# Two-layer encoder: short convolution, dilated ALiBi attention, convolutional FFNs, RMSNorm

A Trainium2 kernel in Tile, and a series of changes to it. Each change is traced through the code, then its result is given.

The kernel keeps the residual `x` and the gain-scaled activations `h` in SBUF, transposed, with features on partitions and 256 tokens along the free dimension. Each fp32 operand of a large matmul is split into a high and a low float32r part, and the products high by high, high by low and low by high are accumulated in a one-bank PSUM tile. Most weights stream by DMA into the `raw` slots, ScalarE and VectorE split them into the `w2` slots, and TensorE consumes them; the RMS factor `rr` is applied after the matmul. Attention takes the softmax of three dilation groups jointly, as one row of 512 scores per query, and a queue of tasks mixes this work with the projection matmuls. Dependencies tracked per tile and the slot counts of each tag order the engines.

## The reference

~~~python
import math
import jax, jax.numpy as jnp
from jax import lax
import numpy as np
D_MODEL = 2048
BATCH = 1
SEQ = 256
DEPTH = 2
N_MIXERS = 2
N_HEADS = 16
HEAD_DIM = D_MODEL // N_HEADS
DILATED_GROUPS = ((128, 1), (512, 4), (2048, 16))
N_GROUPS = len(DILATED_GROUPS)
D_FF = 5632
CONV_W = 3
NORM_EPS = 1e-5
ALIBI_MAX = 8.0
NEG_INF = -1e30
kernel_name = "hybrid_shortconv_dilated_alibi_encoder"
def alibi_slopes(n_heads):
    return jnp.asarray(2.0 ** (-ALIBI_MAX * np.arange(1, n_heads + 1) / n_heads), dtype=jnp.float32)
def rmsnorm(x, g):
    xf = x.astype(jnp.float32)
    y = xf * lax.rsqrt(jnp.mean(xf * xf, axis=-1, keepdims=True) + NORM_EPS)
    return (y * g.astype(jnp.float32)).astype(x.dtype)
def dwconv3(u, w, b):
    up = jnp.pad(u, ((0, 0), (1, 1), (0, 0)))
    return up[:, :-2] * w[0] + up[:, 1:-1] * w[1] + up[:, 2:] * w[2] + b
def short_conv_mixer(h, w_in, conv_w, conv_b, w_out):
    z = h @ w_in
    u, gate_b, gate_c = jnp.split(z, 3, axis=-1)
    y = gate_b * dwconv3(gate_c * u, conv_w, conv_b)
    return y @ w_out
def to_strided(x, d):
    B, S = x.shape[:2]
    rest = x.shape[2:]
    y = x.reshape((B, S // d, d) + rest)
    y = jnp.swapaxes(y, 1, 2)
    return y.reshape((B * d, S // d) + rest)
def from_strided(y, d, B):
    N, L = y.shape[:2]
    rest = y.shape[2:]
    z = y.reshape((B, d, L) + rest)
    z = jnp.swapaxes(z, 1, 2)
    return z.reshape((B, L * d) + rest)
def banded_attention(q, k, v, slopes, dil, half):
    N, L, H, Dh = q.shape
    blk = half
    nb = -(-L // blk)
    Lp = nb * blk
    qb = jnp.pad(q, ((0, 0), (0, Lp - L), (0, 0), (0, 0))).reshape(N, nb, blk, H, Dh)
    kp = jnp.pad(k, ((0, 0), (blk, Lp - L + blk), (0, 0), (0, 0))).reshape(N, nb + 2, blk, H, Dh)
    vp = jnp.pad(v, ((0, 0), (blk, Lp - L + blk), (0, 0), (0, 0))).reshape(N, nb + 2, blk, H, Dh)
    kw = jnp.concatenate([kp[:, :-2], kp[:, 1:-1], kp[:, 2:]], axis=2)
    vw = jnp.concatenate([vp[:, :-2], vp[:, 1:-1], vp[:, 2:]], axis=2)
    qi = jnp.arange(Lp).reshape(nb, blk)
    kj = jnp.arange(nb)[:, None] * blk + jnp.arange(3 * blk)[None, :] - blk
    delta = jnp.abs(kj[:, None, :] - qi[:, :, None])
    valid = (delta <= half) & ((kj >= 0) & (kj < L))[:, None, :]
    s = jnp.einsum('nbqhd,nbkhd->nbhqk', qb, kw).astype(jnp.float32) * (Dh ** -0.5)
    bias = -slopes[None, :, None, None] * (dil * delta).astype(jnp.float32)[:, None, :, :]
    s = jnp.where(valid[:, None, :, :][None], s + bias[None], NEG_INF)
    m = jnp.max(s, axis=-1, keepdims=True)
    p = jnp.exp(s - m)
    den = jnp.sum(p, axis=-1)
    o = jnp.einsum('nbhqk,nbkhd->nbqhd', p, vw.astype(jnp.float32))
    den_t = jnp.swapaxes(den, 2, 3)
    o = o / den_t[..., None]
    lse = jnp.swapaxes(m[..., 0], 2, 3) + jnp.log(den_t)
    return o.reshape(N, Lp, H, Dh)[:, :L], lse.reshape(N, Lp, H)[:, :L]
def dilated_attention_mixer(h, w_qkv, w_out):
    B, S, D = h.shape
    qkv = (h @ w_qkv).reshape(B, S, N_GROUPS, 3, N_HEADS, HEAD_DIM)
    slopes = alibi_slopes(N_HEADS)
    outs, lses = [], []
    for g, (window, dil) in enumerate(DILATED_GROUPS):
        half = (window // 2) // dil
        q = to_strided(qkv[:, :, g, 0], dil)
        k = to_strided(qkv[:, :, g, 1], dil)
        v = to_strided(qkv[:, :, g, 2], dil)
        o, lse = banded_attention(q, k, v, slopes, dil, half)
        outs.append(from_strided(o, dil, B))
        lses.append(from_strided(lse, dil, B))
    wts = jax.nn.softmax(jnp.stack(lses, axis=0), axis=0)
    o = jnp.sum(wts[..., None] * jnp.stack(outs, axis=0), axis=0)
    return o.reshape(B, S, D).astype(h.dtype) @ w_out
def conv_ffn(h, w_up, conv_w, conv_b, w_down):
    u = dwconv3(h @ w_up, conv_w, conv_b)
    a, b = jnp.split(u, 2, axis=-1)
    return (jax.nn.silu(a) * b) @ w_down
def setup_inputs(seed: int = 0) -> dict:
    key = jax.random.key(seed)
    ks = jax.random.split(key, 16)
    D, F = D_MODEL, D_FF
    n_a = (DEPTH + N_MIXERS - 1) // N_MIXERS
    n_b = DEPTH // N_MIXERS
    nrm = lambda k, shape, s: jax.random.normal(k, shape, jnp.float32) * s
    return {
        "x": nrm(ks[0], (BATCH, SEQ, D), 1.0),
        "mix_norm_g": 1.0 + nrm(ks[1], (DEPTH, D), 0.02),
        "ffn_norm_g": 1.0 + nrm(ks[2], (DEPTH, D), 0.02),
        "final_norm_g": 1.0 + nrm(ks[3], (D,), 0.02),
        "sc_w_in": nrm(ks[4], (n_a, D, 3 * D), D ** -0.5),
        "sc_conv_w": nrm(ks[5], (n_a, CONV_W, D), CONV_W ** -0.5),
        "sc_conv_b": nrm(ks[6], (n_a, D), 0.01),
        "sc_w_out": nrm(ks[7], (n_a, D, D), D ** -0.5),
        "attn_w_qkv": nrm(ks[8], (n_b, D, N_GROUPS * 3 * N_HEADS * HEAD_DIM), D ** -0.5),
        "attn_w_out": nrm(ks[9], (n_b, N_HEADS * HEAD_DIM, D), (N_HEADS * HEAD_DIM) ** -0.5),
        "ffn_w_up": nrm(ks[10], (DEPTH, D, 2 * F), D ** -0.5),
        "ffn_conv_w": nrm(ks[11], (DEPTH, CONV_W, 2 * F), CONV_W ** -0.5),
        "ffn_conv_b": nrm(ks[12], (DEPTH, 2 * F), 0.01),
        "ffn_w_down": nrm(ks[13], (DEPTH, F, D), F ** -0.5),
    }
def reference(x, mix_norm_g, ffn_norm_g, final_norm_g, sc_w_in, sc_conv_w, sc_conv_b, sc_w_out,
              attn_w_qkv, attn_w_out, ffn_w_up, ffn_conv_w, ffn_conv_b, ffn_w_down):
    for i in range(DEPTH):
        h = rmsnorm(x, mix_norm_g[i])
        j = i // N_MIXERS
        if i % N_MIXERS == 0:
            x = x + short_conv_mixer(h, sc_w_in[j], sc_conv_w[j], sc_conv_b[j], sc_w_out[j])
        else:
            x = x + dilated_attention_mixer(h, attn_w_qkv[j], attn_w_out[j])
        h = rmsnorm(x, ffn_norm_g[i])
        x = x + conv_ffn(h, ffn_w_up[i], ffn_conv_w[i], ffn_conv_b[i], ffn_w_down[i])
    return rmsnorm(x, final_norm_g)
_drawn_inputs = setup_inputs
def setup_inputs(seed=0):
    import zlib
    import numpy as np
    out = dict(_drawn_inputs(seed))
    spreads = {}
    factors = {'ffn_norm_g': 3.462, 'final_norm_g': 2.944, 'sc_conv_b': 6.7, 'ffn_conv_b': 7.172}
    for name, (base, spread) in spreads.items():
        noise = np.random.default_rng([zlib.crc32(name.encode()), seed]).standard_normal(out[name].shape)
        drawn = base * np.exp(spread * noise) if base else spread * noise
        out[name] = __import__('jax').numpy.asarray(drawn.astype(out[name].dtype))
    for name, factor in factors.items():
        out[name] = (out[name] * factor).astype(out[name].dtype)
    return out
~~~

## The kernel

This version passes the check below.

~~~python
from collections import deque
from contextlib import ExitStack
import numpy as np
import concourse.bass as bass
import concourse.tile as tile
from concourse import mybir
from concourse._compat import with_exitstack
F32 = mybir.dt.float32
F32R = mybir.dt.float32r
AF = mybir.ActivationFunctionType
ALU = mybir.AluOpType
AX = mybir.AxisListType
P = 128
T = 256
D = 2048
KT = D // P
FF = 5632
NF = FF // P
CH = 11
NCH = NF // CH
H = 16
G = 3
EPS = 1e-5
ALIBI_MAX = 8.0
SLOPES = [float(v) for v in (2.0 ** (-ALIBI_MAX * np.arange(1, H + 1) / H)).astype(np.float32)]
RAW = 4
QSCALE = float(P) ** -0.5
@with_exitstack
def encoder_kernel(ctx: ExitStack, tc: tile.TileContext, xT, gs, scw, fcw, dist, w_first, w_in, w_so, w_v, w_qk, w_ao, w_up, w_dn, out):
    nc = tc.nc
    pe, dve, act = nc.tensor, nc.vector, nc.scalar
    cp = ctx.enter_context(tc.tile_pool(name="const", bufs=1))
    wp = ctx.enter_context(tc.tile_pool(name="weights", bufs=1))
    tp = ctx.enter_context(tc.tile_pool(name="temps", bufs=2))
    pp = ctx.enter_context(tc.tile_pool(name="psum", bufs=4, space=bass.MemoryType.PSUM))
    x = cp.tile([P, KT, T], F32, name="x")
    h = cp.tile([P, KT, 2 * T], F32R, name="h")
    g_sb = cp.tile([P, 5, KT], F32, name="g_sb")
    scw_sb = cp.tile([P, KT, 4], F32, name="scw_sb")
    fcw_sb = cp.tile([P, 2, 2 * NF, 4], F32, name="fcw_sb")
    ones = cp.tile([P, P], F32, name="ones")
    ident = cp.tile([P, P], F32, name="ident")
    acc = cp.tile([P, T], F32, name="acc")
    rr = cp.tile([P, T], F32, name="rr")
    eps = cp.tile([P, 2], F32, name="eps")
    rc = cp.tile([P, 2], F32, name="rc")
    dve.memset(ones, 1.0)
    dve.memset(eps, EPS)
    act.activation(rc, eps, AF.Sqrt)
    nc.sync.dma_start(g_sb, gs)
    nc.gpsimd.memset(ident, 0.0)
    nc.gpsimd.affine_select(
        out=ident, in_=ident, compare_op=ALU.not_equal, fill=1.0, base=0, pattern=[[-1, P]], channel_multiplier=1
    )
    def f32(ap):
        return ap.bitcast(F32)
    def split(hi, lo, src):
        ins = act.copy(hi, src)
        dve.tensor_sub(lo, src, f32(hi))
        return ins
    def load_w(src, n):
        raw = wp.tile([P, KT, P], F32, name="raw", tag="raw", bufs=RAW)
        nc.sync.dma_start(raw[:, :n, :], src)
        parts = []
        for k0 in range(0, n, 8):
            m = min(8, n - k0)
            w2 = wp.tile([P, 2, 8, P], F32R, name="w2", tag="w2", bufs=4)
            split(w2[:, 0, :m, :], w2[:, 1, :m, :], raw[:, k0 : k0 + m, :])
            parts += [(w2, k) for k in range(m)]
        return parts
    def mm1(ps, w, a, start, stop):
        pe.matmul(ps, w[:, 0, :], a, start=start, stop=False)
        return pe.matmul(ps[:, :T], w[:, 1, :], a[:, :T], start=False, stop=stop)
    def mm(ps, parts, a, ks):
        n = len(parts)
        ks = list(ks)
        while ks:
            w2 = parts[ks[0]][0]
            now = [k for k in ks if parts[k][0] is w2]
            ks = ks[len(now) :]
            for k in now:
                pe.matmul(ps, w2[:, 0, parts[k][1], :], a[:, k, :], start=k == 0, stop=False)
            for k in now:
                ins = pe.matmul(ps[:, :T], w2[:, 1, parts[k][1], :], a[:, k, :T], start=False, stop=k == n - 1)
        return ins
    def new_ps():
        return pp.tile([P, 2 * T], F32, name="ps", tag="ps", bufs=4)
    def gathered(ps, tag):
        tmp = tp.tile([P, T], F32, name="tmp", tag="tmp")
        act.copy(tmp, ps[:, T:])
        e = tp.tile([P, T], F32, name="e", tag=tag)
        dve.tensor_add(e, ps[:, :T], tmp)
        return e
    def scaled(ps, tag, r, e=None):
        g = gathered(ps, tag)
        if e is None:
            e = g
        dve.tensor_mul(e, g, r)
        return e
    def conv(c, e, w):
        act.activation(c, e, AF.Identity, bias=w[:, 3:4], scale=w[:, 1:2])
        dve.scalar_tensor_tensor(c[:, 1:], e[:, : T - 1], w[:, 0:1], c[:, 1:], op0=ALU.mult, op1=ALU.add)
        dve.scalar_tensor_tensor(c[:, : T - 1], e[:, 1:], w[:, 2:3], c[:, : T - 1], op0=ALU.mult, op1=ALU.add)
    def times_g(j, norm, halves):
        g = g_sb[:, norm, j : j + 1]
        hi, lo, s = h[:, j, :T], h[:, j, T:], x[:, j, :]
        if halves:
            hi, lo = (v.rearrange("p (i m) -> p i m", i=2) for v in (hi, lo))
            s = s.rearrange("p (m i) -> p i m", i=2)
        act.mul(hi, s, g)
        dve.scalar_tensor_tensor(lo, s, g, f32(hi), op0=ALU.mult, op1=ALU.subtract)
    def squares(j):
        if j == 0:
            act.square(acc, x[:, j, :])
        else:
            sq = tp.tile([P, T], F32, name="sq", tag="sq")
            act.square(sq, x[:, j, :])
            dve.tensor_add(acc, acc, sq)
    def ready(j, norm, halves):
        times_g(j, norm, halves)
        squares(j)
    def newton(r, v, t, whole=True):
        dve.tensor_mul(t, r, r)
        dve.tensor_mul(t, t, v)
        dve.tensor_scalar(t, t, -0.5, 1.5, op0=ALU.mult, op1=ALU.add)
        if whole:
            dve.tensor_mul(r, r, t)
    def rms():
        ps = pp.tile([P, 2 * T], F32, name="stat", tag="s", bufs=2)
        pe.matmul(ps[:, :T], ones, acc, start=True, stop=True)
        v = tp.tile([P, T], F32, name="v", tag="tmp")
        dve.tensor_scalar(v, ps[:, :T], 1.0 / D, EPS, op0=ALU.mult, op1=ALU.add)
        sd = tp.tile([P, T], F32, name="sd", tag="sq")
        act.activation(sd, v, AF.Sqrt)
        dve.reciprocal(rr, sd)
        newton(rr, v, tp.tile([P, T], F32, name="t", tag="sq"))
    def add_to_x(ps, j):
        e = gathered(ps, "e0")
        dve.tensor_add(x[:, j, :], x[:, j, :], e)
    def short_conv():
        with tc.tile_pool(name="sc", bufs=1) as sp:
            y = sp.tile([P, KT, 2 * T], F32R, name="y")
            def gate(j, es):
                u, c, b = es
                dve.tensor_mul(u, u, c)
                cv = sp.tile([P, T], F32, name="cv", tag="cv", bufs=2)
                conv(cv, u, scw_sb[:, j, :])
                dve.tensor_mul(b, b, cv)
                split(y[:, j, :T], y[:, j, T:], b)
            pss = [new_ps() for _ in range(3)]
            k0 = 0
            for n in (1, 1, 2, 2, 3, 3, 2, 1, 1):
                ks = slice(k0, k0 + n)
                nc.sync.dma_start(x[:, ks, :], xT[:, ks, :])
                raw = sp.tile([P, 3, 3 * P], F32, name="raw3", tag="raw3", bufs=3)
                nc.sync.dma_start(raw[:, :n, :], w_first[:, ks, :])
                for k in range(k0, k0 + n):
                    times_g(k, 0, False)
                w2 = sp.tile([P, 2, 3, 3 * P], F32R, name="w2s", tag="w2s", bufs=2)
                ins = split(w2[:, 0, :n, :], w2[:, 1, :n, :], raw[:, :n, :])
                for part in range(3):
                    for k in range(k0, k0 + n):
                        w = w2[:, :, k - k0, part * P : (part + 1) * P]
                        mm1(pss[part], w, h[:, k, :], k == 0, k == KT - 1)
                k0 += n
            nc.sync.dma_start(scw_sb, scw)
            for j in range(1, KT):
                es = []
                for part in range(3):
                    w = load_w(w_in[3 * j + part - 3], KT)
                    if j == 1 and part == 0:
                        first = [gathered(ps, f"e{part}") for part, ps in enumerate(pss)]
                        with tc.issue_after(ins.ins):
                            for k in range(KT):
                                squares(k)
                    ps = new_ps()
                    ins = mm(ps, w, h, range(KT))
                    if j == 1 and part == 1:
                        with tc.issue_after(ins.ins):
                            rms()
                        for e in first:
                            dve.tensor_mul(e, e, rr)
                        gate(0, first)
                        nc.sync.dma_start(fcw_sb, fcw)
                    if j == 1 and part == 0:
                        es.append(gathered(ps, "e0"))
                        continue
                    if j == 1 and part == 1:
                        dve.tensor_mul(es[0], es[0], rr)
                    es.append(scaled(ps, f"e{part}", rr))
                gate(j, es)
            for j in range(KT):
                w = load_w(w_so[j], KT)
                ps = new_ps()
                mm(ps, w, y, range(KT))
                add_to_x(ps, j)
                ready(j, 1, False)
    def last(ps, parts, a, j):
        xj = x[:, j, :]
        for k in range(CH):
            w2, i = parts[k]
            pe.matmul(ps[:, :T], w2[:, 0, i, :], a[:, k, T:], start=k == 0, stop=False)
            pe.matmul(ps[:, :T], w2[:, 1, i, :], a[:, k, :T], start=False, stop=False)
            pe.matmul(ps[:, :T], w2[:, 0, i, :], a[:, k, :T], start=False, stop=k == CH - 1)
        dve.tensor_add(xj, xj, ps[:, :T])
        if j < KT - 1:
            squares(j)
            act.mul(xj, xj, g_sb[:, 4, j : j + 1])
            return
        sq = tp.tile([P, T], F32, name="sq", tag="sq")
        act.square(sq, xj)
        st = pp.tile([P, 2 * T], F32, name="stat", tag="s", bufs=2)
        for n, src in enumerate((acc, sq)):
            for i in range(2):
                pe.matmul(
                    st[:, i : i + 1], src[:, i * P : (i + 1) * P], ones[:, 0:1], start=n == 0 and i == 0, stop=n == 1 and i == 1
                )
        dve.tensor_scalar_mul(xj, xj, g_sb[:, 4, j : j + 1])
        v = tp.tile([P, 2], F32, name="v", tag="m")
        dve.tensor_scalar(v, st[:, :2], 1.0 / D, EPS, op0=ALU.mult, op1=ALU.add)
        act.activation(rc, st[:, :2], AF.Sqrt, bias=eps[:, 0:1], scale=1.0 / D)
        dve.reciprocal(rc, rc)
        t = tp.tile([P, 2], F32, name="t", tag="den")
        newton(rc, v, t, False)
        dg = tp.tile([P, T], F32, name="dg", tag="e0")
        for i in range(2):
            dve.tensor_scalar(
                dg[:, i * P : (i + 1) * P], ident, rc[:, i : i + 1], t[:, i : i + 1], op0=ALU.mult, op1=ALU.mult
            )
        rb = pp.tile([P, 2 * T], F32, name="rb", tag="s", bufs=2)
        pe.matmul(rb[:, :T], ones, dg, start=True, stop=True)
        k0 = 0
        for n in (1, 2, 3, 4, 4, 2):
            ks = slice(k0, k0 + n)
            dve.tensor_mul(x[:, ks, :], x[:, ks, :], rb[:, :T].rearrange("p (a t) -> p a t", a=1).broadcast_to((P, n, T)))
            nc.sync.dma_start(out[:, ks, :], x[:, ks, :])
            k0 += n
    def ffn(l, nxt, halves):
        with tc.tile_pool(name=f"ff{l}", bufs=1) as sp:
            def up(c):
                a = sp.tile([P, CH, 2 * T], F32R, name="a", tag="a", bufs=2)
                for i in range(CH):
                    f = c * CH + i
                    cs = []
                    for part in range(2):
                        w = load_w(w_up[l, 2 * f + part], KT)
                        ps = new_ps()
                        mm(ps, w, h, range(KT))
                        if f == 0 and part == 0:
                            rms()
                        e = scaled(ps, f"e{part}", rr)
                        cv = sp.tile([P, T], F32, name="cv", tag=f"cv{part}", bufs=2)
                        conv(cv, e, fcw_sb[:, l, part * NF + f, :])
                        if part == 0:
                            act.activation(cv, cv, AF.Silu)
                        cs.append(cv)
                    dve.tensor_mul(cs[0], cs[0], cs[1])
                    split(a[:, i, :T], a[:, i, T:], cs[0])
                return a
            def down(c, a):
                for j in range(KT):
                    w = load_w(w_dn[l, c, j], CH)
                    ps = new_ps()
                    if c == NCH - 1 and nxt == 4:
                        last(ps, w, a, j)
                        continue
                    mm(ps, w, a, range(CH))
                    add_to_x(ps, j)
                    if c == NCH - 1:
                        ready(j, nxt, halves)
            a = up(0)
            for c in range(1, NCH):
                b = up(c)
                down(c - 1, a)
                a = b
            if nxt == 4:
                warm = tp.tile([P, 2], F32, name="warm", tag="den")
                act.activation(warm, f32(a[:, CH - 1, :2]), AF.Sqrt, bias=eps[:, 0:1], scale=0.0)
            down(NCH - 1, a)
    def attention():
        with tc.tile_pool(name="att", bufs=1) as sp:
            o = sp.tile([P, H, 2 * T], F32R, name="o")
            ds = sp.tile([P, 2, 2 * T], F32, name="ds")
            act.dma_start(ds, dist)
            rp = sp.tile([P, T], F32, name="rp")
            rq = sp.tile([P, T], F32, name="rq")
            vs = {}
            heads = {}
            tasks = deque()
            def norms():
                rms()
                dve.tensor_copy(rp.rearrange("p (i m) -> p i m", i=2), rr.rearrange("p (m i) -> p i m", i=2))
                dve.tensor_scalar_mul(rq, rp, QSCALE)
                for i in range(2):
                    ps = pp.tile([P, 2 * T], F32, name="stat", tag="s", bufs=2)
                    pe.transpose(ps[:, :P], rp[:, i * P : (i + 1) * P], ident)
                    dve.tensor_copy(rc[:, i : i + 1], ps[:, 0:1])
            def v_unit(hp, g):
                first = hp == 0 and g == 0
                if g == 0:
                    v = sp.tile([P, 2, 2, T], F32R, name="v", tag="v0", bufs=2)
                else:
                    v = sp.tile([P, 2, T], F32, name="v", tag=f"v{g}", bufs=2)
                ps = [new_ps(), new_ps()]
                for k0 in range(0, KT, 8):
                    raw = wp.tile([P, 8, T], F32, name="rawv", tag="raw", bufs=RAW)
                    nc.sync.dma_start(raw, w_v[3 * hp + g, :, k0 * T : (k0 + 8) * T])
                    for k1 in range(k0, k0 + 8, 4):
                        w2 = wp.tile([P, 4, 2, T], F32R, name="w2v", tag="w2", bufs=4)
                        split(w2[:, :, 0, :], w2[:, :, 1, :], raw[:, k1 - k0 : k1 - k0 + 4, :])
                        for k in range(k1, k1 + 4):
                            for i in range(2):
                                pe.matmul(ps[i], h[:, k, i * P : (i + 1) * P], w2[:, k - k1, :, :], start=k == 0, stop=False)
                        for k in range(k1, k1 + 4):
                            for i in range(2):
                                pe.matmul(
                                    ps[i][:, :T], h[:, k, T + i * P : T + (i + 1) * P], w2[:, k - k1, 0, :],
                                    start=False, stop=k == KT - 1,
                                )
                if first:
                    norms()
                for i in range(2):
                    tmp = tp.tile([P, T], F32, name="tmp", tag="tmp")
                    act.mul(tmp, ps[i][:, T:], rc[:, i : i + 1])
                    e = tp.tile([P, T], F32, name="e", tag="e0") if g == 0 else v[:, i, :]
                    dve.scalar_tensor_tensor(e, ps[i][:, :T], rc[:, i : i + 1], tmp, op0=ALU.mult, op1=ALU.add)
                    if g == 0:
                        split(v[:, i, 0, :], v[:, i, 1, :], e)
                vs[hp, g] = v
            def qk_unit(hd, g, part):
                w = load_w(w_qk[(hd * G + g) * 2 + part], KT)
                ps = new_ps()
                mm(ps, w, h, range(KT))
                r = rp if part else rq
                if g == 0:
                    e = scaled(ps, "e1", r)
                    t = sp.tile([P, 2 * T], F32R, name="qk", tag=f"qk{part}", bufs=2)
                    split(t[:, :T], t[:, T:], e)
                else:
                    t = sp.tile([P, T], F32, name="qkf", tag=f"qkf{part}", bufs=3)
                    scaled(ps, "e1", r, t)
                heads[hd, g, part] = t
            def mm3(out, l, lc, r, rc_, start, stop):
                lh, ll = l[:, lc], l[:, lc.start + T : lc.stop + T]
                rh, rl = r[:, rc_], r[:, rc_.start + T : rc_.stop + T]
                pe.matmul(out, lh, rh, start=start, stop=False)
                pe.matmul(out, lh, rl, start=False, stop=False)
                pe.matmul(out, ll, rh, start=False, stop=stop)
            def scores(hd, g):
                q, k = heads.pop((hd, g, 0)), heads.pop((hd, g, 1))
                if g == 0:
                    heads[hd] = [pp.tile([P, 2 * T], F32, name="s", tag="s", bufs=2) for _ in range(2)]
                for i in range(2):
                    s = heads[hd][i]
                    c = slice(i * P, (i + 1) * P)
                    if g == 0:
                        mm3(s[:, :T], q, c, k, slice(0, T), True, True)
                    else:
                        pe.matmul(s[:, T + (g - 1) * P : T + g * P], q[:, c], k[:, c], start=True, stop=True)
            def softmax(hd, i):
                s = heads[hd][i]
                b = sp.tile([P, 2 * T], F32, name="b", tag="b", bufs=2)
                dve.scalar_tensor_tensor(b, ds[:, i, :], -SLOPES[hd], s, op0=ALU.mult, op1=ALU.add)
                m = tp.tile([P, 1], F32, name="m", tag="m")
                dve.tensor_reduce(m, b, axis=AX.X, op=ALU.max, negate=True)
                den = tp.tile([P, 1], F32, name="den", tag="den")
                act.activation(b, b, AF.Exp, bias=m, accum_out=den)
                inv = tp.tile([P, 1], F32, name="inv", tag="inv")
                dve.reciprocal(inv, den)
                dve.tensor_scalar_mul(b, b, inv)
                heads[hd, "p", i] = b
            def transposes(hd, i):
                b = heads.pop((hd, "p", i))
                pt = pp.tile([P, 4, P], F32, name="pt", tag="pt", bufs=1)
                for n in range(4):
                    pe.transpose(pt[:, n, :], b[:, n * P : (n + 1) * P], ident)
                if i == 0:
                    heads[hd, "t"] = (
                        sp.tile([P, 2, 2, T], F32R, name="pT", tag="pT", bufs=1),
                        sp.tile([P, 2, T], F32, name="pF", tag="pF", bufs=1),
                    )
                t, tf = heads[hd, "t"]
                c = slice(i * P, (i + 1) * P)
                split(t[:, 0, :, c], t[:, 1, :, c], pt[:, 0:2, :])
                act.copy(tf[:, :, c], pt[:, 2:4, :])
            def pv(hd):
                t, tf = heads.pop((hd, "t"))
                c = slice((hd % 2) * P, (hd % 2 + 1) * P)
                ot = pp.tile([P, T], F32, name="ot", tag="ot", bufs=1)
                v = vs[hd // 2, 0]
                for j in range(2):
                    for vi, ti in ((0, 0), (0, 1), (1, 0)):
                        pe.matmul(ot, v[:, j, vi, c], t[:, ti, j, :], start=j == vi == ti == 0, stop=False)
                for g in (1, 2):
                    v = vs[hd // 2, g]
                    for i in range(2):
                        q = slice(i * P, (i + 1) * P)
                        pe.matmul(ot[:, q], v[:, i, c], tf[:, g - 1, q], start=False, stop=g == 2 and i == 1)
                hi, lo = (o[:, hd, z : z + T].rearrange("p (m i) -> p i m", i=2) for z in (0, T))
                src = ot.rearrange("p (i m) -> p i m", i=2)
                act.copy(hi, src)
                dve.tensor_sub(lo, src, f32(hi))
            def step(n=1):
                for _ in range(n):
                    if tasks:
                        tasks.popleft()()
            for hp in range(H // 2):
                for g in range(G):
                    v_unit(hp, g)
                    step()
                for hd in (2 * hp, 2 * hp + 1):
                    for g in range(G):
                        qk_unit(hd, g, 0)
                        step()
                        qk_unit(hd, g, 1)
                        step()
                        tasks.append(lambda hd=hd, g=g: scores(hd, g))
                    tasks.append(lambda hd=hd: (softmax(hd, 0), softmax(hd, 1)))
                    tasks.append(lambda hd=hd: transposes(hd, 0))
                    tasks.append(lambda hd=hd: transposes(hd, 1))
                    tasks.append(lambda hd=hd: pv(hd))
            first = []
            for j in range(2):
                w = load_w(w_ao[j], KT)
                ps = new_ps()
                mm(ps, w, o, range(KT - 1))
                step(3)
                first.append((ps, w))
            while tasks:
                step()
            for j in range(KT):
                if j < 2:
                    ps, w = first[j]
                    mm(ps, w, o, range(KT - 1, KT))
                else:
                    w = load_w(w_ao[j], KT)
                    ps = new_ps()
                    mm(ps, w, o, range(KT))
                add_to_x(ps, j)
                ready(j, 3, False)
    short_conv()
    ffn(0, 2, True)
    attention()
    ffn(1, 4, False)
def distances():
    big = np.float32(1e33)
    r = np.arange(P)
    out = np.full((P, 2, 2 * T), big, np.float32)
    for i in range(2):
        tq = (2 * r + i)[:, None]
        tk = np.concatenate([2 * r, 2 * r + 1])[None, :]
        d = np.abs(tq - tk)
        out[:, i, :T] = np.where(d <= 64, d, big)
        tk = (2 * r + i)[None, :]
        d = np.abs(tq - tk)
        for n, (dil, half) in enumerate(((4, 64), (16, 64))):
            out[:, i, T + n * P : T + (n + 1) * P] = np.where((d % dil == 0) & (d // dil <= half), d, big)
    return out
def kernel(x, mix_norm_g, ffn_norm_g, final_norm_g, sc_w_in, sc_conv_w, sc_conv_b, sc_w_out,
           attn_w_qkv, attn_w_out, ffn_w_up, ffn_conv_w, ffn_conv_b, ffn_w_down):
    import concourse.bacc as bacc
    from concourse.bass_utils import run_bass_kernel_spmd
    def arr(a):
        return np.asarray(a)
    def con(a):
        return np.ascontiguousarray(a)
    def tiles(w):
        w = arr(w)
        *b, k, n = w.shape
        w = w.reshape(*b, k // P, P, n // P, P)
        nb = len(b)
        w = w.transpose(*range(nb), nb + 2, nb + 1, nb, nb + 3)
        return w.reshape(*b, n // P, P, k // P * P)
    def vec(v):
        v = arr(v)
        v = v.reshape(*v.shape[:-1], v.shape[-1] // P, P)
        return np.moveaxis(v, -1, 0)
    xT = con(arr(x)[0].T.reshape(KT, P, T).transpose(1, 0, 2))
    gs = con(np.stack(
        [vec(arr(mix_norm_g)[0]), vec(arr(ffn_norm_g)[0]), vec(arr(mix_norm_g)[1]), vec(arr(ffn_norm_g)[1]), vec(final_norm_g)],
        axis=1))
    scw = con(np.concatenate([vec(arr(sc_conv_w)[0]), vec(sc_conv_b)], axis=1).transpose(0, 2, 1))
    fcw = con(np.concatenate([vec(ffn_conv_w), vec(ffn_conv_b)[:, :, None, :]], axis=2).transpose(0, 1, 3, 2))
    w_in = tiles(arr(sc_w_in)[0]).reshape(3, KT, P, KT * P)
    w_in = con(w_in[[0, 2, 1]].transpose(1, 0, 2, 3)).reshape(3 * KT, P, KT * P)
    w_first = con(w_in[:3].reshape(3, P, KT, P).transpose(1, 2, 0, 3)).reshape(P, KT, 3 * P)
    w_so = con(tiles(arr(sc_w_out)[0]))
    qkv = arr(attn_w_qkv)[0].reshape(KT, P, G, 3, H, P)
    w_qk = con(qkv[:, :, :, :2].transpose(4, 2, 3, 1, 0, 5)).reshape(H * G * 2, P, KT * P)
    w_v = con(qkv[:, :, :, 2].reshape(KT, P, G, H // 2, 2 * P).transpose(3, 2, 1, 0, 4)).reshape(H // 2 * G, P, KT * 2 * P)
    w_ao = con(tiles(arr(attn_w_out)[0]))
    w_up = tiles(ffn_w_up).reshape(2, 2, NF, P, KT * P)
    w_up = con(w_up.transpose(0, 2, 1, 3, 4)).reshape(2, 2 * NF, P, KT * P)
    w_dn = arr(ffn_w_down).reshape(2, NCH, CH, P, KT, P)
    w_dn = con(w_dn.transpose(0, 1, 4, 3, 2, 5)).reshape(2, NCH, KT, P, CH * P)
    named = dict(xT=xT, gs=gs, scw=scw, fcw=fcw, dist=distances(), w_first=w_first, w_in=w_in[3:], w_so=w_so, w_v=w_v, w_qk=w_qk,
                 w_ao=w_ao, w_up=w_up, w_dn=w_dn)
    nc = bacc.Bacc("TRN2", target_bir_lowering=False, num_devices=1)
    arrays, args = {}, {}
    for name, a in named.items():
        arrays[f"in_{name}"] = a
        args[name] = nc.dram_tensor(f"in_{name}", a.shape, mybir.dt.from_np(a.dtype), kind="ExternalInput").ap()
    args["out"] = nc.dram_tensor("out_y", (P, KT, T), F32, kind="ExternalOutput").ap()
    with tile.TileContext(nc) as tc:
        encoder_kernel(tc, **args)
    r = run_bass_kernel_spmd(nc, [arrays], core_ids=[0])
    y = np.asarray(r.results[0]["out_y"])
    return con(y.transpose(1, 0, 2).reshape(D, T).T)[None]
~~~

## The check

Each version is built for the chip and then run in the instruction-level simulator with its race detector on. The run must end, and the outputs must be finite and agree with the reference within bounds. A version can fail by a data race (a PSUM bank conflict among them), a semaphore race, a deadlock, NaN or inf, wrong values, a read of memory that it has not written, or a refusal by the build. The simulator fills memory that was never written with NaN and refuses most reads of bytes that still belong to an earlier tile. Tile gives a tile its slot at its first write; tiles of one tag take their slots in the order in which the code first writes them, while other ready work may be reordered; a deadlock over slots is found when the kernel is built.

## Change 1, to the kernel above

~~~diff
--- before.py
+++ after.py
@@ -314,16 +314,14 @@
                         for k in range(k1, k1 + 4):
                             for i in range(2):
                                 pe.matmul(
-                                    ps[i][:, :T], h[:, k, T + i * P : T + (i + 1) * P], w2[:, k - k1, 0, :],
+                                    ps[i], h[:, k, T + i * P : T + (i + 1) * P], w2[:, k - k1, 0, :],
                                     start=False, stop=k == KT - 1,
                                 )
                 if first:
                     norms()
                 for i in range(2):
-                    tmp = tp.tile([P, T], F32, name="tmp", tag="tmp")
-                    act.mul(tmp, ps[i][:, T:], rc[:, i : i + 1])
                     e = tp.tile([P, T], F32, name="e", tag="e0") if g == 0 else v[:, i, :]
-                    dve.scalar_tensor_tensor(e, ps[i][:, :T], rc[:, i : i + 1], tmp, op0=ALU.mult, op1=ALU.add)
+                    act.mul(e, ps[i], rc[:, i : i + 1])
                     if g == 0:
                         split(v[:, i, 0, :], v[:, i, 1, :], e)
                 vs[hp, g] = v
~~~

In `v_unit`, the matmuls with the low half of `h` now target all of `ps[i]`, and one `act.mul` from `ps[i]` to `e` replaces the copy through `tmp` and the fused add. Two things are to be checked: whether `e` receives the sum of the two halves of `ps[i]` scaled by `rc`, and whether `ps[i]` and `w2[:, k - k1, 0, :]` agree in column count.

`ps[i]` comes from `new_ps()`, a tile of `[P, 2 * T]`, so 512 columns. `e` is `[P, T]` for `g == 0` and `v[:, i, :]` otherwise, 256 columns either way. `act.mul(e, ps[i], rc[:, i : i + 1])` is elementwise: "ScalarE: Activation LUTs" in the Trainium skill gives each output as a function of scale times one input plus a bias. Nothing in it adds column c to column 256 + c, so `e` does not receive the sum of the halves, and 512 inputs face 256 outputs. This is a fault, but it stands after the k loops.

Inside those loops `w2` is `[P, 4, 2, T]`. The first matmul moves `w2[:, k - k1, :, :]`, 2 × 256 = 512 columns, which equals the width of `ps[i]`. The changed matmul moves `w2[:, k - k1, 0, :]`, 256 columns, into all 512 columns of `ps[i]`.

A matmul yields one output column per moving column, so these operands do not agree. The first such call, at `hp` 0, `g` 0, `k` 0, `i` 0, is refused, ahead of `act.mul`.

Verdict: the build refuses it.

Result: the version was refused by the build.

~~~text
AssertionError: matmul output free dimension mismatch: expected 256 (rhs free dimension), but got 512
  line 503, in kernel: encoder_kernel(tc, **args)
  line 441, in encoder_kernel: attention()
  line 407, in attention: v_unit(hp, g)
  line 316, in v_unit: pe.matmul(
~~~

## Change 2, to the kernel above

~~~diff
--- before.py
+++ after.py
@@ -24,6 +24,9 @@
 ALIBI_MAX = 8.0
 SLOPES = [float(v) for v in (2.0 ** (-ALIBI_MAX * np.arange(1, H + 1) / H)).astype(np.float32)]
 RAW = 4
+TPAD = 16
+OFF = 16
+W2 = 2 * 8 * P + 64
 QSCALE = float(P) ** -0.5
 @with_exitstack
 def encoder_kernel(ctx: ExitStack, tc: tile.TileContext, xT, gs, scw, fcw, dist, w_first, w_in, w_so, w_v, w_qk, w_ao, w_up, w_dn, out):
@@ -33,17 +36,17 @@
     wp = ctx.enter_context(tc.tile_pool(name="weights", bufs=1))
     tp = ctx.enter_context(tc.tile_pool(name="temps", bufs=2))
     pp = ctx.enter_context(tc.tile_pool(name="psum", bufs=4, space=bass.MemoryType.PSUM))
+    g_sb = cp.tile([P, 5, KT], F32, name="g_sb")
+    eps = cp.tile([P, 2], F32, name="eps")
+    rc = cp.tile([P, 2], F32, name="rc")
     x = cp.tile([P, KT, T], F32, name="x")
     h = cp.tile([P, KT, 2 * T], F32R, name="h")
-    g_sb = cp.tile([P, 5, KT], F32, name="g_sb")
     scw_sb = cp.tile([P, KT, 4], F32, name="scw_sb")
     fcw_sb = cp.tile([P, 2, 2 * NF, 4], F32, name="fcw_sb")
     ones = cp.tile([P, P], F32, name="ones")
     ident = cp.tile([P, P], F32, name="ident")
     acc = cp.tile([P, T], F32, name="acc")
     rr = cp.tile([P, T], F32, name="rr")
-    eps = cp.tile([P, 2], F32, name="eps")
-    rc = cp.tile([P, 2], F32, name="rc")
     dve.memset(ones, 1.0)
     dve.memset(eps, EPS)
     act.activation(rc, eps, AF.Sqrt)
@@ -64,9 +67,10 @@
         parts = []
         for k0 in range(0, n, 8):
             m = min(8, n - k0)
-            w2 = wp.tile([P, 2, 8, P], F32R, name="w2", tag="w2", bufs=4)
-            split(w2[:, 0, :m, :], w2[:, 1, :m, :], raw[:, k0 : k0 + m, :])
-            parts += [(w2, k) for k in range(m)]
+            w2 = wp.tile([P, W2], F32R, name="w2", tag="w2", bufs=4)
+            hi, lo = (w2[:, z : z + 8 * P].rearrange("p (k c) -> p k c", k=8) for z in (0, 8 * P + OFF))
+            split(hi[:, :m, :], lo[:, :m, :], raw[:, k0 : k0 + m, :])
+            parts += [((hi, lo), k) for k in range(m)]
         return parts
     def mm1(ps, w, a, start, stop):
         pe.matmul(ps, w[:, 0, :], a, start=start, stop=False)
@@ -77,12 +81,14 @@
         while ks:
             w2 = parts[ks[0]][0]
             now = [k for k in ks if parts[k][0] is w2]
+            hi, lo = w2
             ks = ks[len(now) :]
             for k in now:
-                pe.matmul(ps, w2[:, 0, parts[k][1], :], a[:, k, :], start=k == 0, stop=False)
+                pe.matmul(ps, hi[:, parts[k][1], :], a[:, k, :], start=k == 0, stop=False)
             for k in now:
-                ins = pe.matmul(ps[:, :T], w2[:, 1, parts[k][1], :], a[:, k, :T], start=False, stop=k == n - 1)
+                ins = pe.matmul(ps[:, :T], lo[:, parts[k][1], :], a[:, k, :T], start=False, stop=k == n - 1)
         return ins
+    tp.tile([P, TPAD], F32, name="padt", tag="padt", bufs=1)
     def new_ps():
         return pp.tile([P, 2 * T], F32, name="ps", tag="ps", bufs=4)
     def gathered(ps, tag):
@@ -198,10 +204,10 @@
     def last(ps, parts, a, j):
         xj = x[:, j, :]
         for k in range(CH):
-            w2, i = parts[k]
-            pe.matmul(ps[:, :T], w2[:, 0, i, :], a[:, k, T:], start=k == 0, stop=False)
-            pe.matmul(ps[:, :T], w2[:, 1, i, :], a[:, k, :T], start=False, stop=False)
-            pe.matmul(ps[:, :T], w2[:, 0, i, :], a[:, k, :T], start=False, stop=k == CH - 1)
+            (hi, lo), i = parts[k]
+            pe.matmul(ps[:, :T], hi[:, i, :], a[:, k, T:], start=k == 0, stop=False)
+            pe.matmul(ps[:, :T], lo[:, i, :], a[:, k, :T], start=False, stop=False)
+            pe.matmul(ps[:, :T], hi[:, i, :], a[:, k, :T], start=False, stop=k == CH - 1)
         dve.tensor_add(xj, xj, ps[:, :T])
         if j < KT - 1:
             squares(j)
@@ -306,7 +312,8 @@
                     raw = wp.tile([P, 8, T], F32, name="rawv", tag="raw", bufs=RAW)
                     nc.sync.dma_start(raw, w_v[3 * hp + g, :, k0 * T : (k0 + 8) * T])
                     for k1 in range(k0, k0 + 8, 4):
-                        w2 = wp.tile([P, 4, 2, T], F32R, name="w2v", tag="w2", bufs=4)
+                        w2 = wp.tile([P, W2], F32R, name="w2v", tag="w2", bufs=4)
+                        w2 = w2[:, OFF : OFF + 8 * T].rearrange("p (k z c) -> p k z c", k=4, z=2)
                         split(w2[:, :, 0, :], w2[:, :, 1, :], raw[:, k1 - k0 : k1 - k0 + 4, :])
                         for k in range(k1, k1 + 4):
                             for i in range(2):
~~~

The change declares `g_sb`, `eps` and `rc` first, adds a `padt` tile, and makes each `w2` a flat tile of `W2` columns with offset views. Two things are to be checked: whether `mm` issues every k exactly once, beginning with `start`, when it groups by `parts[k][0] is w2`, and whether the enlarged `w2` slots and `padt` fit SBUF beside the `att` pool.

`parts += [((hi, lo), k) for k in range(m)]` evaluates `(hi, lo)` anew for each k, so every entry holds its own tuple object. In `mm`, `parts[k][0] is w2` is therefore true for `ks[0]` alone. `now` has length one, `ks = ks[len(now) :]` drops exactly that k, and the loop runs 16 times for `range(KT)`. Each k gets one `hi` and one `lo` matmul in ascending order, and only k = 0 carries `start`. The split calls with `range(KT - 1)` and `range(KT - 1, KT)` cover 0 to 14 and 15.

A `w2` slot is 2112 columns, 8448 bytes per partition; the views end at 1040 + 1024 = 2064 and 16 + 2048 = 2064. With small tiles rounded to 32 bytes, four `w2` slots take 33792, four `raw` slots 32768, the constants 55680, the temporaries with `padt` 10496, and `att` 79872. The sum is 212608. "SBUF — State Buffer" in the Trainium skill leaves about 208 KiB, about 212800 bytes, and the `sc` and `ff` pools are smaller than `att`, so everything fits.

Verdict: it passes the check.

Result: the version passed the check.

## Change 3, on top of change 2

~~~diff
--- before.py
+++ after.py
@@ -25,8 +25,12 @@
 SLOPES = [float(v) for v in (2.0 ** (-ALIBI_MAX * np.arange(1, H + 1) / H)).astype(np.float32)]
 RAW = 4
 TPAD = 16
-OFF = 16
 W2 = 2 * 8 * P + 64
+HI = 16
+LO = 8 * P + 64
+LOV = 0
+LOS = 9 * P + 64
+HIV = 4 * 2 * P + 16
 QSCALE = float(P) ** -0.5
 @with_exitstack
 def encoder_kernel(ctx: ExitStack, tc: tile.TileContext, xT, gs, scw, fcw, dist, w_first, w_in, w_so, w_v, w_qk, w_ao, w_up, w_dn, out):
@@ -68,25 +72,19 @@
         for k0 in range(0, n, 8):
             m = min(8, n - k0)
             w2 = wp.tile([P, W2], F32R, name="w2", tag="w2", bufs=4)
-            hi, lo = (w2[:, z : z + 8 * P].rearrange("p (k c) -> p k c", k=8) for z in (0, 8 * P + OFF))
+            hi, lo = (w2[:, z : z + 8 * P].rearrange("p (k c) -> p k c", k=8) for z in (HI, LO))
             split(hi[:, :m, :], lo[:, :m, :], raw[:, k0 : k0 + m, :])
             parts += [((hi, lo), k) for k in range(m)]
         return parts
     def mm1(ps, w, a, start, stop):
-        pe.matmul(ps, w[:, 0, :], a, start=start, stop=False)
-        return pe.matmul(ps[:, :T], w[:, 1, :], a[:, :T], start=False, stop=stop)
+        pe.matmul(ps, w[0], a, start=start, stop=False)
+        return pe.matmul(ps[:, :T], w[1], a[:, :T], start=False, stop=stop)
     def mm(ps, parts, a, ks):
         n = len(parts)
-        ks = list(ks)
-        while ks:
-            w2 = parts[ks[0]][0]
-            now = [k for k in ks if parts[k][0] is w2]
-            hi, lo = w2
-            ks = ks[len(now) :]
-            for k in now:
-                pe.matmul(ps, hi[:, parts[k][1], :], a[:, k, :], start=k == 0, stop=False)
-            for k in now:
-                ins = pe.matmul(ps[:, :T], lo[:, parts[k][1], :], a[:, k, :T], start=False, stop=k == n - 1)
+        for k in ks:
+            (hi, lo), i = parts[k]
+            pe.matmul(ps, hi[:, i, :], a[:, k, :], start=k == 0, stop=False)
+            ins = pe.matmul(ps[:, :T], lo[:, i, :], a[:, k, :T], start=False, stop=k == n - 1)
         return ins
     tp.tile([P, TPAD], F32, name="padt", tag="padt", bufs=1)
     def new_ps():
@@ -162,11 +160,12 @@
                 nc.sync.dma_start(raw[:, :n, :], w_first[:, ks, :])
                 for k in range(k0, k0 + n):
                     times_g(k, 0, False)
-                w2 = sp.tile([P, 2, 3, 3 * P], F32R, name="w2s", tag="w2s", bufs=2)
-                ins = split(w2[:, 0, :n, :], w2[:, 1, :n, :], raw[:, :n, :])
+                w2 = sp.tile([P, LOS + 9 * P], F32R, name="w2s", tag="w2s", bufs=2)
+                w2 = [w2[:, z : z + 9 * P].rearrange("p (k c) -> p k c", k=3) for z in (HI, LOS)]
+                ins = split(w2[0][:, :n, :], w2[1][:, :n, :], raw[:, :n, :])
                 for part in range(3):
                     for k in range(k0, k0 + n):
-                        w = w2[:, :, k - k0, part * P : (part + 1) * P]
+                        w = [v[:, k - k0, part * P : (part + 1) * P] for v in w2]
                         mm1(pss[part], w, h[:, k, :], k == 0, k == KT - 1)
                 k0 += n
             nc.sync.dma_start(scw_sb, scw)
@@ -203,12 +202,16 @@
                 ready(j, 1, False)
     def last(ps, parts, a, j):
         xj = x[:, j, :]
-        for k in range(CH):
-            (hi, lo), i = parts[k]
-            pe.matmul(ps[:, :T], hi[:, i, :], a[:, k, T:], start=k == 0, stop=False)
-            pe.matmul(ps[:, :T], lo[:, i, :], a[:, k, :T], start=False, stop=False)
-            pe.matmul(ps[:, :T], hi[:, i, :], a[:, k, :T], start=False, stop=k == CH - 1)
-        dve.tensor_add(xj, xj, ps[:, :T])
+        if j < KT - 1:
+            mm(ps, parts, a, range(CH))
+            add_to_x(ps, j)
+        else:
+            for k in range(CH):
+                (hi, lo), i = parts[k]
+                pe.matmul(ps[:, :T], hi[:, i, :], a[:, k, T:], start=k == 0, stop=False)
+                pe.matmul(ps[:, :T], lo[:, i, :], a[:, k, :T], start=False, stop=False)
+                pe.matmul(ps[:, :T], hi[:, i, :], a[:, k, :T], start=False, stop=k == CH - 1)
+            dve.tensor_add(xj, xj, ps[:, :T])
         if j < KT - 1:
             squares(j)
             act.mul(xj, xj, g_sb[:, 4, j : j + 1])
@@ -313,24 +316,24 @@
                     nc.sync.dma_start(raw, w_v[3 * hp + g, :, k0 * T : (k0 + 8) * T])
                     for k1 in range(k0, k0 + 8, 4):
                         w2 = wp.tile([P, W2], F32R, name="w2v", tag="w2", bufs=4)
-                        w2 = w2[:, OFF : OFF + 8 * T].rearrange("p (k z c) -> p k z c", k=4, z=2)
-                        split(w2[:, :, 0, :], w2[:, :, 1, :], raw[:, k1 - k0 : k1 - k0 + 4, :])
+                        lo, hi = (w2[:, z : z + 4 * T].rearrange("p (k c) -> p k c", k=4) for z in (LOV, HIV))
+                        split(hi, lo, raw[:, k1 - k0 : k1 - k0 + 4, :])
+                        both = w2[:, : 2 * HIV].rearrange("p (z c) -> p z c", z=2)
                         for k in range(k1, k1 + 4):
+                            c = (k - k1) * T
                             for i in range(2):
-                                pe.matmul(ps[i], h[:, k, i * P : (i + 1) * P], w2[:, k - k1, :, :], start=k == 0, stop=False)
-                        for k in range(k1, k1 + 4):
-                            for i in range(2):
+                                pe.matmul(ps[i], h[:, k, i * P : (i + 1) * P], both[:, :, c : c + T], start=k == 0, stop=False)
                                 pe.matmul(
-                                    ps[i][:, :T], h[:, k, T + i * P : T + (i + 1) * P], w2[:, k - k1, 0, :],
+                                    ps[i][:, T:], h[:, k, T + i * P : T + (i + 1) * P], hi[:, k - k1, :],
                                     start=False, stop=k == KT - 1,
                                 )
                 if first:
                     norms()
                 for i in range(2):
                     tmp = tp.tile([P, T], F32, name="tmp", tag="tmp")
-                    act.mul(tmp, ps[i][:, T:], rc[:, i : i + 1])
+                    act.mul(tmp, ps[i][:, :T], rc[:, i : i + 1])
                     e = tp.tile([P, T], F32, name="e", tag="e0") if g == 0 else v[:, i, :]
-                    dve.scalar_tensor_tensor(e, ps[i][:, :T], rc[:, i : i + 1], tmp, op0=ALU.mult, op1=ALU.add)
+                    dve.scalar_tensor_tensor(e, ps[i][:, T:], rc[:, i : i + 1], tmp, op0=ALU.mult, op1=ALU.add)
                     if g == 0:
                         split(v[:, i, 0, :], v[:, i, 1, :], e)
                 vs[hp, g] = v
~~~

The change gives the high and low weights new offsets, interleaves their matmuls per k, swaps the halves of `ps[i]` in `v_unit`, and sends `last` through `mm` except at the final j. Two things are to be checked: whether `both` selects only written low and high columns for the intended halves of `ps[i]`, and whether all `hi` and `lo` views are disjoint and inside their tiles.

`lo` occupies columns 0 to 1023 (`LOV` = 0) and `hi` columns 1040 to 2063 (`HIV` = 1040), four blocks of 256 each. `both` cuts columns 0 to 2079 into two rows of 1040. With `c` in 0, 256, 512, 768, `both[:, :, c : c + T]` takes 256 columns from each row and ends at 1024 within it, so the unwritten columns 1024 to 1039 and 2064 to 2079 stay out. The 512 moving columns put the low-weight product in `ps[i][:, :T]` and the high-weight product in `ps[i][:, T:]`, where the low part of `h` times `hi` is added. `tmp` reads the first half, the fused operation adds the second, and both are scaled by `rc`.

In `load_w`, `hi` spans 16 to 1039 and `lo` 1088 to 2111 of 2112 columns. In `short_conv`, the views span 16 to 1167 and 1216 to 2367 of 2368. All are disjoint and inside. In `last`, `add_to_x` sums both halves that `mm` fills, and the final j keeps its three products in `ps[:, :T]`.

Verdict: it passes the check.

Result: the version passed the check.
